# A change to a kernel

A Trainium2 kernel in raw Bass. Each change is traced through the code before it is run; then its result is given, and at the end why.

## The inputs

From the reference program:

~~~python
D_MODEL = 1024
BATCH = 1
SEQ = 512
DEPTH = 2
GRID_W = 64
N_HEADS = 16
N_KV_HEADS = 4
HEAD_DIM = D_MODEL // N_HEADS
GROUP = N_HEADS // N_KV_HEADS
Q_BLOCK = 128
ROPE_THETA = 10000.0
ATTN_QKV = N_HEADS * HEAD_DIM + 2 * N_KV_HEADS * HEAD_DIM
GLA_HEADS = 4
GLA_DK = D_MODEL // 2 // GLA_HEADS
GLA_DV = D_MODEL // GLA_HEADS
GLA_QK = GLA_HEADS * GLA_DK
GLA_V = GLA_HEADS * GLA_DV
GATE_RANK = 16
GATE_TAU = 16.0
GLA_CHUNK = 64
GLA_IN = 2 * GLA_QK + 2 * GLA_V + 2 * GATE_RANK
D_FF = 4 * D_MODEL
N_MIXERS = 2
N_ATTN = (DEPTH + 1) // 2
N_GLA = DEPTH // 2
EPS = 1e-6
DEPTH_2 = 1
CHUNK = 64
HEAD_DIM_2 = 64
A_HEADS = 4
A_LEFT_CHUNKS = 8
A_MAX_REL = 128
B_HEADS = 4
C_HEADS = 4
IDX_HEADS = 4
IDX_DIM = 64
TOPK_MAX = 256
N_BRANCH = 3
MIX_W = 256
D_FF_2 = 2816
CONV_W = 3
NEG = -1e30
N_IN = sum(COL_SIZES)
_drawn_inputs = setup_inputs
def setup_inputs(seed=0):
    out = dict(first_inputs(seed))
    for name, value in second_inputs(seed + 1).items():
        if name != "x":
            out[name + "_2"] = value
    return out
def setup_inputs(seed=0):
    import zlib
    import numpy as np
    out = dict(_drawn_inputs(seed))
    spreads = {}
    factors = {'attn_q_norm': 5.477,
     'attn_k_norm': 5.869,
     'b_ada_2': 2.711,
     'b_gate_2': 27.701,
     'rel_table_2': 4.588,
     'conv_b_2': 8.0,
     'gla_b_gate': 2.755}
    for name, (base, spread) in spreads.items():
        noise = np.random.default_rng([zlib.crc32(name.encode()), seed]).standard_normal(out[name].shape)
        drawn = base * np.exp(spread * noise) if base else spread * noise
        out[name] = __import__('jax').numpy.asarray(drawn.astype(out[name].dtype))
    for name, factor in factors.items():
        out[name] = (out[name] * factor).astype(out[name].dtype)
    return out
~~~

## The kernel

This version passes the check below. Parts that the changes do not touch are left out, as marked.

~~~python
from contextlib import ExitStack
import numpy as np
import concourse.bass as bass
import concourse.mybir as mybir
F32 = mybir.dt.float32
F32R = mybir.dt.float32r
ALU = mybir.AluOpType
ACT = mybir.ActivationFunctionType
AX = mybir.AxisListType.X
P = 128
S = 512
D = 1024
KT = D // P
# ... lines 14 to 44 left out
PRM = {}
# ... lines 46 to 55 left out
def build(nc, xT_d, wb_d, ada_d, prm_d, con_d, rope_d, gup_d, rel_d, sel_d, out_d):
    with ExitStack() as ctx:
        def sb(name, shape, dt=F32, scope=ctx):
            return scope.enter_context(nc.sbuf_tensor(name, shape, dt))
        def sem(name):
            return ctx.enter_context(nc.semaphore(name))
# ... lines 62 to 76 left out
        ones = sb("ones", [P, P])
        modT = sb("modT", [P, 48])
        gain2 = sb("gain2", [P, 4, KT])
        sq = sb("sq", [P, 2, 1024])
        with ExitStack() as scope:
            cum2 = sb("cum2", [P, S], F32R, scope)
        rstd = sb("rstd", [P, S])
        identr = sb("identr", [P, P], F32R)
        ps = ctx.enter_context(nc.psum_tensor("ps", [P, 8, S], F32))
        trow = sq[:].rearrange("p a (b s) -> p (a b) s", s=S)
# ... lines 87 to 89 left out
        def mat(at):
            return con[:, at:at + P]
# ... lines 92 to 145 left out
        ff = scoped([
            ("y", [P, KT, S], F32), ("f_hi", [P, 2, 2, S], F32R), ("f_lo", [P, 2, 2, S], F32R),
            ("f_c", [P, 2, 1024], F32), ("f_r", [P, 2, 1024], F32), ("f_prm", [P, 2, 8], F32)])
        y = ff["y"]
        x_in = [sem(f"x_in{c}") for c in range(4)]
        prm_in, con_in, rope_in, rope2_in, gup_in = map(sem, ("prm_in", "con_in", "rope_in", "rope2_in", "gup_in"))
        ones_set, ident_set = sem("ones_set"), sem("ident_set")
        w_in = [sem("w_in0"), sem("w_in1")]
        hi_done, split_done = sem("hi_done"), sem("split_done")
        block_done = sem("block_done")
        n_sq, n_ssq, n_std, n_fold = sem("n_sq"), sem("n_ssq"), sem("n_std"), sem("n_folded")
        n_row, n_hi, n_app, n_gained = sem("n_row"), sem("n_hi"), sem("n_app"), sem("n_gained")
        chain = sem("dve_chain")
        achain = sem("act_chain")
        out_st = sem("out_st")
# ... lines 161 to 169 left out
        def split_hi(act, b, slot):
            act.wait_ge(w_in[slot], _land(b, slot))
            if not (isinstance(b, int) and b < 2):
                act.wait_ge(block_done, b - 1)
            act.activation(w_hi[:, slot], w_raw[:, slot], ACT.Copy).then_inc(hi_done, 1)
# ... lines 175 to 179 left out
        def quarter_hi(act, b, slot, i):
            if i == 0:
                act.wait_ge(w_in[slot], _land(b, slot))
                act.wait_ge(block_done, b - 1)
            w = slice(512 * i, 512 * i + 512)
            ins = act.activation(w_hi[:, slot, w], w_raw[:, slot, w], ACT.Copy)
# ... lines 186 to 204 left out
        def wtile(slot, at):
            return w_hi[:, slot, at:at + P], w_lo[:, slot, at:at + P]
        def pe_block(pe, b, slot, hh, pair, rows=None, ntiles=2, each=None, tiles=range(KT)):
            pe.wait_ge(split_done, b + 1)
            for k in tiles:
                if rows is not None:
                    pe.wait_ge(n_app, rows + k + 1)
# ... lines 212 to 216 left out
            return last.then_inc(block_done, 1) if KT - 1 in tiles else last
        def pe_token_block(pe, b, slot, pair, width=256, count=True, after=None):
# ... lines 219 to 229 left out
            return last.then_inc(block_done, 1) if count else last
        two = lambda ap: ap.rearrange("p (a s) -> p a s", a=2)
        def pair_(i):
            return ps[:, 2 * i:2 * i + 2, :]
        HH = (h_hi, h_lo)
        def squares(n):
            return {5: mx["x_sq"], 7: ff["f_c"]}.get(n, sq)
        G_ROOT, G_BOTH = con[:, IDENT + 80:IDENT + 88], con[:, IDENT + 88:IDENT + 96]
# ... lines 238 to 240 left out
        def ssq_before(n):
            return sum(1 if i in WHOLE else 2 if i in FOLDED else 4 for i in range(n))
        def folds_before(n):
            return sum(4 if i in WHOLE else 2 for i in FOLDED if i < n)
        def square_slot(n, j):
            return min(j, 1) if n in FOLDED else j % 2
        APART = (2, 4, 8)
        n_half = sem("n_half")
        def third_square(n):
            return (ff["f_r"][:, 1] if n == 8 else ml["m_r"][:, 0]).rearrange("p (a s) -> p a s", a=2)
        def act_square(act, n, j, src):
            if n in APART and j >= 2:
                if j == 3:
                    act.wait_ge(n_fold, folds_before(n) + 1)
                to = third_square(n) if j == 2 else two(sq[:, 1])
                for i in range(2):
                    scale = G_ROOT[:, 2 * j + i:2 * j + i + 1] if n == 4 else 1.0
                    ins = act.activation(to[:, i, :], src[:, 2 * j + i, :], ACT.Square, scale=scale)
                    if j == 3 and i == 0:
                        ins.then_inc(n_half, 1)
                ins.then_inc(n_sq, 1)
                return
            if j >= 2 and n in FOLDED:
                act.wait_ge(n_fold, folds_before(n) + j - 1)
            elif j >= 2:
                act.wait_ge(n_ssq, ssq_before(n) + j - 1)
            elif n in (5, 7):
                act.wait_ge(n_app, 8 * (n - 1))
            elif n > 0:
                act.wait_ge(n_app, 8 * n)
            to = squares(n)[:, square_slot(n, j)].rearrange("p (a s) -> p a s", a=2)
            if n == 4:
                for i in range(2):
                    ins = act.activation(to[:, i, :], src[:, 2 * j + i, :], ACT.Square, scale=G_ROOT[:, 2 * j + i:2 * j + i + 1])
            else:
                ins = act.activation(to, src[:, 2 * j:2 * j + 2, :], ACT.Square)
            ins.then_inc(n_sq, 1)
        def pe_ssq(pe, n, j, bank):
            folded = n in FOLDED
            if folded and j < 2:
                return
            if n in WHOLE:
                if j == 3:
# ... lines 284 to 297 stand in the diff
        def pool_fold(pool, n, js=None):
            for j in js or ((1,) if n in APART else (1, 2, 3) if n in WHOLE else (1, 2)):
                pool.wait_ge(n_sq, 4 * n + j + 1)
                if j >= 2:
                    pool.wait_ge(n_fold, folds_before(n) + j - 1)
                pool.tensor_tensor(squares(n)[:, 0], squares(n)[:, 0], squares(n)[:, 1], ALU.add).then_inc(n_fold, 1)
            if n in WHOLE and j == 3:
                pool.wait_ge(n_fold, folds_before(n) + 3)
                half = squares(n)[:, 0]
                pool.tensor_tensor(half[:, 0:S], half[:, 0:S], half[:, S:2 * S], ALU.add).then_inc(n_fold, 1)
        def dve_fold(dve, n):
            dve.wait_ge(n_sq, 4 * n + 3)
            dve.wait_ge(n_fold, folds_before(n) + 1)
            dve.tensor_tensor(two(sq[:, 0]), two(sq[:, 0]), third_square(n), ALU.add).then_inc(n_fold, 1)
        def act_std(act, n, bank):
            act.wait_ge(n_ssq, ssq_before(n + 1))
            to = X_R4[:] if n == 5 else rstd[:]
            alink(act, act.activation(to, ps[:, bank, :], ACT.Ln, bias=EPS2 if n == 4 else pc("eps"), scale=1.0 / D))
            act.activation(to, to, ACT.Exp, scale=-0.5).then_inc(n_std, 1)
        def dve_rstd(dve, n):
            dve.wait_ge(n_std, n + 1)
        def act_norm_h(act, n, m, bank, shift=None):
            act_std(act, n, bank)
            for k in range(KT):
                act.wait_ge(n_row, 8 * m + k + 1)
                if shift is None:
                    act.activation(h_hi[:, k, :], trow[:, k % 4], ACT.Copy).then_inc(n_hi, 1)
                else:
                    act.activation(h_hi[:, k, :], trow[:, k % 4], ACT.Identity, bias=shift[:, k:k + 1]).then_inc(n_hi, 1)
        def dve_norm_h(dve, n, m, gain, shift=None):
            dve_rstd(dve, n)
            for k in range(KT + 1):
                if k < KT:
                    if k >= 4:
                        dve.wait_ge(n_app, 8 * n + k - 3)
                    dve.scalar_tensor_tensor(out=trow[:, k % 4], in0=x[:, k, :], scalar=gain[:, k:k + 1], in1=rstd[:],
                                             op0=ALU.mult, op1=ALU.mult).then_inc(n_row, 1)
                if k >= 1:
# ... lines 336 to 339 left out
                    if shift is None:
                        dve.tensor_tensor(h_lo[:, i, :], trow[:, i % 4], hi, ALU.subtract).then_inc(n_app, 1)
                    else:
                        dve.scalar_tensor_tensor(out=h_lo[:, i, :], in0=trow[:, i % 4], scalar=shift[:, i:i + 1], in1=hi,
                                                 op0=ALU.add, op1=ALU.subtract).then_inc(n_app, 1)
        def dve_norm_x(dve, n, gain, k):
            if k == 0:
                dve_rstd(dve, n)
            dve.scalar_tensor_tensor(out=x[:, k, :], in0=x[:, k, :], scalar=gain[:, k:k + 1], in1=X_R4[:],
                                     op0=ALU.mult, op1=ALU.mult).then_inc(n_app, 1)
        def both_gains_dve(dve):
            gf = pc("final", 0, KT)
            dve.memset(EPS2, EPS * EPS)
            dve.tensor_tensor(G_ROOT, gf, gf, ALU.mult)
            dve.tensor_tensor(G_BOTH, gf, gain2[:, 0, :], ALU.mult).then_inc(g_both, 1)
            dve.wait_ge(g_both, 1)
        def both_gains_act(act):
            act.wait_ge(g_both, 1)
# ... lines 358 to 377 stand in the diff
                act.activation(ml["m_xhi"][:, k, :], x[:, k, :], ACT.Copy, scale=pc("norm_mlp", 8 * i + k)).then_inc(n_gained, 1)
        def mlp_lo(dve, i, j):
            for k in (2 * j, 2 * j + 1):
                dve.wait_ge(n_gained, 8 * i + k + 1)
                dve.scalar_tensor_tensor(out=ml["m_xlo"][:, k, :], in0=x[:, k, :], scalar=pc("norm_mlp", 8 * i + k),
                                         in1=ml["m_xhi"][:, k, :].bitcast(F32), op0=ALU.mult, op1=ALU.subtract).then_inc(n_app, 1)
        def proj_pair(i, j):
            return 3 if j == 0 else j % 2
        def pe_proj(pe, i, b0, hh, n, bank, each, tiles=range(KT)):
            for j in range(4):
                b = b0 + j
                if j >= 2:
                    pe.wait_ge(proj_ev, 4 * i + j - 1)
                pe_block(pe, b, b % 2, hh, proj_pair(i, j), each=each if j == 0 else None, tiles=tiles if j == 0 else range(KT))
                if j >= 1 and i == 2:
                    pe_ssq(pe, n, j - 1, bank)
            if i == 2:
                pe_ssq(pe, n, 3, bank)
        def act_proj(act, i, b0, n, src, bank):
            for j in range(4):
# ... lines 398 to 407 stand in the diff
            for j in range(4):
                b = b0 + j
                dve.wait_ge(block_done, b + 1)
                d = dst[:, 2 * j:2 * j + 2, :]
                if add:
                    dve.tensor_tensor(d, d, pair_(proj_pair(i, j)), ALU.add).then_inc(proj_ev, 1)
                    dve.wait_ge(proj_ev, 4 * i + j + 1)
                    mlp_lo(dve, i, j)
                else:
                    dve.tensor_copy(d, pair_(proj_pair(i, j))).then_inc(proj_ev, 1)
                if j < 3:
                    next_lo(dve, b + 2, b % 2)
        a_raw, a_aux, a_rs, a_rows, a_qhi, a_ready, a_vset, a_v_in, a_dup = map(sem, (
            "a_raw", "a_aux", "a_rs_s", "a_rows", "a_qhi", "a_ready", "a_vset", "a_v_in", "a_dup"))
        a_swap = (sem("a_swapped0"), sem("a_swapped1"))
        a_S, a_top, a_exp, a_T, a_pt, a_PV, a_ln, a_inv_s, a_on, a_oh, a_ol = map(sem, (
            "a_scores", "a_max", "a_exp", "a_turned", "a_p_turned", "a_pv", "a_ln", "a_inv_s", "a_o_norm", "a_o_hi", "a_o_lo"))
        V_BLOCK, LAST = 4, 4
        BLOCK_OF = (0, 1, 2, 3, 5)
        twice_row = lambda row: row.unsqueeze(1).to_broadcast([P, 2, S])
        NU = 4 * 16
# ... lines 429 to 432 left out
        def a_pair(j):
            return pair_((j + 1) % 2)
# ... lines 435 to 440 left out
        def attn_pe(pe):
# ... lines 442 to 450 left out
            for j in range(N_QKV):
# ... lines 452 to 456 left out
                elif j == 0 or j > V_BLOCK:
# ... lines 458 to 478 left out
            def turn(u):
# ... lines 480 to 485 left out
                for c in range(TT):
                    w = slice(c * P, (c + 1) * P)
                    last = pe.transpose(ps[:, 2 + u % 2, w], trow[:, u % 4, w], identr[:].bitcast(F32))
# ... lines 489 to 500 left out
            def project(tiles):
                pe_block(pe, B_WO0, B_WO0 % 2, a_out, proj_pair(0, 0), each=lambda k: pe.wait_ge(a_ol, k + 1), tiles=tiles)
# ... lines 503 to 515 left out
        def attn_act(act):
            def evacuate(a):
                j = BLOCK_OF[a]
                act.wait_ge(block_done, B_QKV + j + 1)
# ... lines 520 to 523 left out
                act.activation(two(at_["a_sq"][:]), a_pair(j), ACT.Square)
                act.activation(two(at_["a_g"][:, a % 2]), a_pair(j), ACT.Copy, scale=pc("kg" if a == 0 else "qg")).then_inc(a_raw, 1)
            def root(a):
# ... lines 527 to 529 left out
                at = 0 if a == LAST else 4
                alink(act, act.activation(two(at_["a_rs"][:]), ps[:, at:at + 2, :], ACT.Ln, bias=pc("eps"), scale=1.0 / HD))
                act.activation(at_["a_rs"][:], at_["a_rs"][:], ACT.Exp, scale=-0.5).then_inc(a_rs, 1)
            def q_hi(a):
                act.wait_ge(a_rows, a + 1)
                for r in range(2):
                    dst = kv_heads("a_kh", r)[own[r]] if a == 0 else a_q2[own[r], 2 * a - 2:2 * a, r, :]
                    act.activation(dst, two(at_["a_rot"][own[r], a % 2]), ACT.Copy).then_inc(a_qhi, 1)
            def take_v():
                act.wait_ge(block_done, B_QKV + V_BLOCK + 1)
                act.wait_ge(a_vset, 1)
                for r in range(2):
                    act.activation(v_heads("a_v", r), v_tokens(r), ACT.Copy).then_inc(a_v_in, 1)
# ... lines 543 to 551 left out
            def probs(u):
# ... lines 553 to 555 left out
                act.activation(trow[:, u % 4], ps[:, 4 + u % 4, :], ACT.Exp, bias=at_["a_nmax"][:, u:u + 1]).then_inc(a_exp, 1)
            def inverse(h):
# ... lines 558 to 563 left out
                act.activation(inv, inv, ACT.Exp, scale=-1.0).then_inc(a_inv_s, 1)
            def out_hi(t):
                act.wait_ge(a_on, 2 * t + 2)
                act.activation(a_q2[:, t, 0, :], at_["a_o"][:, t % 2, :], ACT.Copy).then_inc(a_oh, 1)
# ... lines 568 to 582 left out
        def attn_dve(dve):
            def cosine(a):
# ... lines 585 to 589 left out
                dve.tensor_tensor(two(at_["a_rot"][:, a % 2]), two(at_["a_g"][:, a % 2]), twice_row(at_["a_cos"][:]), ALU.mult)
            def sine(a):
                dve.wait_ge(a_swap[a % 2], 64 * (a // 2 + 1))
                sw = two(at_["a_sw"][:, a % 2])
                link(dve, dve.tensor_tensor(sw, sw, twice_row(at_["a_sin"][:]), ALU.mult))
            def rotated(a):
                rot = at_["a_rot"][:, a % 2]
                link(dve, dve.tensor_tensor(rot, rot, at_["a_sw"][:, a % 2], ALU.add))
            def rooted(a):
                rot = at_["a_rot"][:, a % 2]
                dve.wait_ge(a_rs, a + 1)
                dve.scalar_tensor_tensor(out=rot, in0=rot, scalar=1.0 if a == 0 else HD ** -0.5,
                                         in1=at_["a_rs"][:], op0=ALU.mult, op1=ALU.mult).then_inc(a_rows, 1)
            def low(a, r):
# ... lines 604 to 606 left out
                rot = two(at_["a_rot"][own[r], a % 2])
                if a == 0:
                    ins = dve.tensor_tensor(kv_heads("a_kl", r)[own[r]], rot, kv_heads("a_kh", r)[own[r]].bitcast(F32), ALU.subtract)
                else:
                    at = slice(2 * a - 2, 2 * a)
                    ins = dve.tensor_tensor(a_q2[own[1 - r], at, r, :], rot, a_q2[own[r], at, r, :].bitcast(F32), ALU.subtract)
# ... lines 613 to 634 left out
            def normed(h):
# ... lines 636 to 639 left out
                dve.tensor_tensor(at_["a_o"][own[r], t % 2, :], ps[own[r], r, :], at_["a_inv"][own[r]], ALU.mult).then_inc(a_on, 1)
# ... lines 641 to 659 left out
        def attn_pool(pool):
            pool.memset(at_["a_v"][:], 1.0).then_inc(a_vset, 1)
            def swap(a):
# ... lines 663 to 665 left out
                for i in range(4):
                    to, of = slice(32 * i, 32 * i + 32), slice(32 * (i ^ 1), 32 * (i ^ 1) + 32)
                    pool.dma_start(at_["a_sw"][to, a % 2], at_["a_g"][of, a % 2]).then_inc(a_swap[a % 2], 16)
# ... lines 669 to 680 left out
        m_relu, m_hi, m_lo, m_out, m_add = map(sem, ("m_relu", "m_hi_s", "m_lo_s", "m_out", "m_add"))
# ... lines 682 to 686 left out
        def mlp_out(pe, i, u, par, b, slot, after=None):
# ... lines 688 to 690 left out
            for q in range(4):
# ... lines 692 to 697 left out
                last.then_inc(m_out if q < 3 else block_done, 1)
                if after is not None:
                    after(q)
        def mlp_pe(pe, i, b0, n, after_norm=None):
            mlp_in(pe, i, 0, 0, b0, b0 % 2, rows=8 * (n - 1), each=lambda k: pe.wait_ge(proj_ev, 4 * i + 3) if k == 0 else None)
# ... lines 703 to 720 left out
        def mlp_act_in(act, i, u, par, b, slot, more=True):
            c = MLP_UNITS * i + u
            act.wait_ge(block_done, b + 1)
            split_hi(act, b + 2, slot)
            act.wait_ge(m_relu, c + 1)
            r = two(ml["m_r"][:, par])
            act.activation(ml["m_hi"][:, par], r, ACT.Square)
            act.activation(r, r, ACT.Square).then_inc(m_hi, 1)
# ... lines 729 to 746 left out
        def mlp_dve_add(dve, i, u, q, b):
# ... lines 748 to 750 left out
            else:
                dve.wait_ge(block_done, b + 1)
# ... lines 753 to 755 left out
            dve.tensor_tensor(xd, xd, pair_(2 + q % 2), ALU.add).then_inc(m_add, 1)
        def mlp_dve_in(dve, i, u, par, b, slot, prev=True):
            c = MLP_UNITS * i + u
            dve.wait_ge(block_done, b + 1)
            r = ml["m_r"][:, par]
            if isinstance(u, int) and u == 0:
                dve.wait_ge(n_std, 2 * i + 2)
            if not (isinstance(u, int) and i == 0 and u < 2):
                dve.wait_ge(m_lo, c - 1)
            dve.scalar_tensor_tensor(out=two(r), in0=pair_(par), scalar=0.0, in1=rstd[:].unsqueeze(1).to_broadcast([P, 2, S]),
                                     op0=ALU.max, op1=ALU.mult).then_inc(m_relu, 1)
# ... lines 767 to 793 left out
        g_ev, g_ev2, g_log, g_xr, g_x2, g_b, g_e1, g_e2, g_qk = map(sem, (
            "g_ev", "g_ev2", "g_logits", "g_x_ready", "g_soft", "g_cum", "g_exp", "g_expn", "g_qk"))
        g_aT, g_ac, g_qi, g_am, g_kd, g_kT, g_kc, g_ckv, g_st, g_O, g_sq, g_ss, g_rt, g_oh, g_ol, g_row = map(sem, (
            "g_aT", "g_a_copied", "g_q_inter", "g_a_masked", "g_kd_s", "g_kT", "g_kt_s", "g_ckv", "g_states", "g_O", "g_sq",
            "g_ss", "g_root", "g_o_hi", "g_o_lo", "g_row"))
        g_or = sem("g_o_rooted")
# ... lines 800 to 812 left out
        def gla_pe(pe, b0, rows):
# ... lines 814 to 822 left out
            def within(h):
                for d in range(2):
                    e, bank = 2 * h + d, half_of(h) + 2 * d
# ... lines 826 to 858 left out
            for h in range(GLA_H):
# ... lines 860 to 867 left out
                bank = half_of(h)
# ... lines 869 to 890 left out
            pe_block(pe, B_WO1, B_WO1 % 2, HH, proj_pair(1, 0), each=lambda k: pe.wait_ge(g_ol, k + 1), tiles=range(2))
            sums(GLA_H - 1)
        def gla_act(act, b0):
# ... lines 894 to 905 left out
            def exps(d):
                act.wait_ge(g_b, d + 1)
                act.activation(gl["g_dec"][:, d], gl["g_tot"][:], ACT.Exp, scale=INV_TAU)
                act.activation(gl["g_x"][:], gl["g_t"][:], ACT.Exp, scale=INV_TAU).then_inc(g_e1, 1)
                act.wait_ge(g_e1, d + 1)
                act.activation(gl["g_t"][:], gl["g_t"][:], ACT.Exp, scale=-INV_TAU).then_inc(g_e2, 1)
            def turned(h):
                for d in range(2):
# ... lines 914 to 916 left out
                    act.activation(gl["g_kt"][:, d], ps[:, half_of(h) + 2 * d + 1, :].rearrange("p (t k) -> p t k", t=TT), ACT.Copy).then_inc(g_kc, 1)
            for j in range(N_GLA):
                b = b0 + j
                act.wait_ge(block_done, b + 1)
                if j == 0:
                    act.activation(gl["g_z"][:], ps[0:32, 0, :], ACT.Copy).then_inc(g_ev, 1)
                elif j < 5:
                    t, i = ("g_q", 2 * (j - 1)) if j < 3 else ("g_k", 2 * (j - 3))
                    act.activation(gl[t][:, 0, i:i + 2, :], pair_(j % 2), ACT.Copy, scale=GLA_DK ** -0.5 if j < 3 else 1.0).then_inc(g_ev, 1)
                elif j < 9:
                    c = 256 * (j - 5)
                    act.activation(gl["g_v"][:, :, c:c + 256], pair_(j % 2).rearrange("p a (b n) -> p (a b) n", n=256), ACT.Copy).then_inc(g_ev, 1)
                else:
                    i = 2 * (j - 9)
                    act.activation(gl["g_r"][:, i:i + 2, :], pair_(j % 2), ACT.Silu).then_inc(g_ev, 1)
# ... lines 932 to 943 left out
            for h in range(GLA_H):
                act.wait_ge(g_O, h + 1)
                if h == 0:
                    act.wait_ge(n_app, 8 * 3)
                else:
                    act.wait_ge(g_ss, h)
                act.activation(two(sq[:, 0]), ps[:, half_of(h):half_of(h) + 2, :], ACT.Square).then_inc(g_sq, 1)
# ... lines 951 to 960 left out
        def gla_dve(dve, b0):
# ... lines 962 to 1019 left out
            def states(h, d):
                prev = None
                for i, n in enumerate(chunks_of(d)):
                    to = n + 1 if d == 0 else n - 1
# ... lines 1024 to 1306 left out
        def mix_act(act, b0):
            def tokens(pair, n0, n1):
                return pair_(pair).rearrange("p a (b n) -> p (a b) n", n=256)[:, :, n0:n1]
            def raw(a, j, pair):
                act.wait_ge(block_done, b0 + j + 1)
                if a >= 1:
                    act.wait_ge(x_rot, a)
                act.activation(two(mx["x_g"][:]), pair_(pair), ACT.Copy).then_inc(x_raw, 1)
            def keys(i, pair, r):
                act.activation(by_parity("b_k2", r)[own[r]], pair_(pair)[own[r]], ACT.Copy).then_inc(x_khi, 1)
            def queries(i, pair, r):
                act.activation(by_parity("b_q2", r)[own[r]], pair_(pair)[own[r]], ACT.Copy, scale=HD ** -0.5).then_inc(x_qhi, 1)
            def values_of(pair):
# ... lines 1320 to 1322 left out
                for r in range(2):
                    act.activation(dst[:, :, :, r, 64 * r:64 * r + 64], src[:, :, :, r, :], ACT.Copy).then_inc(x_v, 1)
# ... lines 1325 to 1328 left out
            act.activation(mx["c_kh"][:], two(mx["x_rot"][:])[:, 0:1, :], ACT.Copy).then_inc(c_hi, 1)
            act.wait_ge(block_done, b0 + 3)
            act.activation(F_LOG, ps[0:4, 6, :], ACT.Identity, bias=pc("b_forget")[0:4]).then_inc(f_raw, 1)
            act.activation(C_WI, tokens(0, 132, 136), ACT.Copy, scale=0.5).then_inc(x_wi, 1)
# ... lines 1333 to 1342 left out
            for i, (qt, h) in enumerate(SCORES):
# ... lines 1344 to 1347 left out
                act.activation(trow[:, i % 3, 0:n], ps[:, 4 + i % 4, 0:n], ACT.Relu, scale=HD ** -0.5).then_inc(i_relu, 1)
# ... lines 1349 to 1351 left out
            act.activation(BIAS_HI, BIAS_RAW, ACT.Copy).then_inc(x_bhi, 1)
            act.wait_ge(block_done, b0 + 5)
# ... lines 1354 to 1356 left out
            act.wait_ge(block_done, b0 + 6)
# ... lines 1358 to 1360 left out
            act.wait_ge(block_done, b0 + 7)
# ... lines 1362 to 1369 left out
            def turned(u):
# ... lines 1371 to 1374 left out
                act.activation(x_pt[:, u % 2, 0:n], ps[:, 3, 0:n], ACT.Copy).then_inc(X_pt, 1)
            def inverse(g):
# ... lines 1377 to 1383 left out
                act.activation(inv, inv, ACT.Exp, scale=-1.0).then_inc(X_inv, 1)
            def out_hi(pair):
                act.wait_ge(X_on, 2 * pair + 2)
                act.activation(mx["x_yhi"][:, y_tile(pair), :], mx["x_o"][:, pair % 2, :], ACT.Copy).then_inc(X_oh, 1)
            def take(i, half):
                b = b0 + FIRST_FILL + i
                if half == 0:
                    act.wait_ge(block_done, b + 1)
# ... lines 1392 to 1412 left out
            for s in range(X_UNITS + 4):
                if s < X_UNITS:
                    probs(s)
                if s == 1:
                    act.wait_ge(x_rot, 3)
                    for r in range(2):
                        act.activation(by_parity("c_q2", r)[own[r]], two(mx["x_rot"][own[r]]), ACT.Copy, scale=HD ** -0.5).then_inc(c_hi, 1)
# ... lines 1420 to 1431 left out
        def mix_dve(dve, b0):
            def rope(a):
# ... lines 1434 to 1448 left out
                if a == 0:
                    dve.tensor_tensor(rot[:, 0, :], rot[:, 0, :], g[:, 0, :], ALU.add)
                    dve.tensor_tensor(mx["x_ki"][:, 0, :], rot[:, 1, :], g[:, 1, :], ALU.add).then_inc(x_rot, 1)
# ... lines 1452 to 1455 left out
                elif a == 1:
                    dve.tensor_tensor(mx["x_qi"][:], rot, g, ALU.add).then_inc(x_rot, 1)
                else:
                    dve.tensor_tensor(rot, rot, g, ALU.add).then_inc(x_rot, 1)
            def c_queries_lo():
                dve.wait_ge(x_rot, 3)
                for r in range(2):
                    dve.wait_ge(c_hi, r + 2)
                    dve.scalar_tensor_tensor(out=by_parity("c_q2", r)[own[1 - r]], in0=two(mx["x_rot"][own[r]]), scalar=HD ** -0.5,
                                             in1=by_parity("c_q2", r)[own[r]].bitcast(F32), op0=ALU.mult, op1=ALU.subtract).then_inc(c_lo, 1)
# ... lines 1466 to 1487 left out
            def index_scores():
                dve.wait_ge(x_wi, 1)
                for i, (qt, h) in enumerate(SCORES):
# ... lines 1491 to 1494 left out
                    if h == 0:
                        dve.tensor_scalar(sc, trow[:, i % 3, 0:n], w, None, ALU.mult).then_inc(i_acc, 1)
                    else:
                        dve.scalar_tensor_tensor(out=sc, in0=trow[:, i % 3, 0:n], scalar=w, in1=sc, op0=ALU.mult, op1=ALU.add).then_inc(i_acc, 1)
# ... lines 1499 to 1501 left out
            def top_k(r0, r1):
                for r in range(r0, r1):
                    at = [0, 0]
                    for i, qt in enumerate(TURNS[r]):
                        dve.max(X_M8[:, 8 * i:8 * i + 8], mask_of(qt)).then_inc(chain, 1)
                        links["d"] += 1
                        at[i] = links["d"]
                    for i, qt in enumerate(TURNS[r]):
                        dve.wait_ge(chain, at[i])
# ... lines 1511 to 1513 left out
                    for qt in TURNS[r]:
                        if sum(turn.count(qt) for turn in TURNS[:r + 1]) == TOPK // 8:
                            dve.tensor_scalar(mask_r(qt), mask_of(qt), TAKEN, NEG, ALU.not_equal, ALU.mult).then_inc(m_set, 1)
            def keys_lo(i, pair, r):
                dve.wait_ge(x_khi, 2 * i + r + 1)
                dve.tensor_tensor(by_parity("b_kl", r)[own[r]], pair_(pair)[own[r]], by_parity("b_k2", r)[own[r]].bitcast(F32), ALU.subtract).then_inc(x_klo, 1)
            def queries_lo(i, pair, r):
                dve.wait_ge(x_qhi, 2 * i + r + 1)
                dve.scalar_tensor_tensor(out=by_parity("b_q2", r)[own[1 - r]], in0=pair_(pair)[own[r]], scalar=HD ** -0.5,
                                         in1=by_parity("b_q2", r)[own[r]].bitcast(F32), op0=ALU.mult, op1=ALU.subtract).then_inc(x_qlo, 1)
# ... lines 1524 to 1543 left out
            def normed(g):
# ... lines 1545 to 1547 left out
                dve.tensor_tensor(o, ps[own[r], 6 + r, :], o, ALU.mult).then_inc(X_on, 1)
# ... lines 1549 to 1565 left out
        def mix_pool(pool, b0):
# ... lines 1567 to 1571 left out
            def swap(a):
# ... lines 1573 to 1576 left out
                elif a == 2:
                    pool.wait_ge(x_rot, 2)
                for i in range(4):
                    to, of = slice(32 * i, 32 * i + 32), slice(32 * (i ^ 1), 32 * (i ^ 1) + 32)
                    pool.dma_start(mx["x_rot"][to], mx["x_g"][of]).then_inc(x_swap, 16)
# ... lines 1582 to 1592 left out
            pool.wait_ge(block_done, b0)
# ... lines 1594 to 1608 left out
            for i in range(2):
                g = mx["x_g"][:, i * S:(i + 1) * S]
                ins = pool.tensor_tensor(g, g, mx["x_cos"][:], ALU.mult)
# ... lines 1612 to 1631 left out
        def merge_pe(pe, b0):
            def gate(p, br, b):
                pe_block(pe, b, b % 2, HH, LATE_GATES[p, br])
            def branch(p, b, free):
                pe.wait_ge(split_done, b + 1)
                for br in range(3):
# ... lines 1638 to 1642 left out
                    last.then_inc(t_br if br < 2 else block_done, 1)
# ... lines 1644 to 1660 left out
        def merge_act(act, b0):
# ... lines 1662 to 1666 left out
            def gate(p, br, b):
                act.wait_ge(block_done, b + 1)
# ... lines 1669 to 1673 left out
            def merged(p):
                act.wait_ge(t_sum, p + 1)
                act.activation(mx["x_mhi"][:, 2 * p:2 * p + 2, :], two(mx["x_m"][:, p % 2]), ACT.Copy).then_inc(t_hi, 1)
# ... lines 1677 to 1696 left out
        def merge_dve(dve, b0):
            def merge(p):
                m = mx["x_m"][:, p % 2]
                for br in range(3):
                    if br < 2:
                        dve.wait_ge(t_br, 2 * p + br + 1)
                    else:
                        dve.wait_ge(block_done, b0 + (1, 3, 5, 9)[p] + 1)
# ... lines 1705 to 1710 left out
                    dve.tensor_tensor(two(out), two(g), pair_(BRANCH_PAIR[p][br]), ALU.mult).then_inc(t_use, 1)
                    dve.wait_ge(t_use, 3 * p + br + 1)
                    if br >= 1:
                        ins = dve.tensor_tensor(m, m, g, ALU.add)
# ... lines 1715 to 1717 left out
            def low(p):
                dve.wait_ge(t_sum, p + 1)
                dve.wait_ge(t_hi, p + 1)
                dve.tensor_tensor(mx["x_mlo"][:, 2 * p:2 * p + 2, :], two(mx["x_m"][:, p % 2]), mx["x_mhi"][:, 2 * p:2 * p + 2, :].bitcast(F32),
# ... lines 1722 to 1742 left out
        f_pr, f_ce, f_t1, f_conv, f_ge, f_gm, f_hs, f_ls, f_out, f_add, y_zero = map(sem, (
# ... lines 1744 to 1749 left out
        def ffn_down(pe, u, b, slot, after=None):
            pe.wait_ge(f_ls, u + 1)
            pe.wait_ge(split_done, b + 1)
            for q in range(4):
                if not (isinstance(u, int) and u == 0 and q < 2):
                    pe.wait_ge(f_add, u * 4 + (q - 1))
                for k in range(2):
                    for n in range(2):
                        last = three(pe, ps[:, 4 + 2 * (q % 2) + n, :], wtile(slot, k * 1024 + (2 * q + n) * P),
                                     (ff["f_hi"][:, f_par(u), k, :], ff["f_lo"][:, f_par(u), k, :]), k == 0, k == 1)
                last.then_inc(f_out if q < 3 else block_done, 1)
# ... lines 1761 to 1781 left out
        def ffn_act(act, b0, n):
            def unit(u, b, d, first=False, last=False):
                slot = (b0 if first else b0 + 3 * d - 1) % 2
                p_ = d % 2
                act.wait_ge(block_done, b + 1)
# ... lines 1787 to 1789 left out
                for i in range(2):
                    ins = act.activation(ff["f_c"][:, p_, i * S:(i + 1) * S], ps[:, i, :], ACT.Identity,
                                         bias=ff["f_prm"][:, p_, 4 * i + 3:4 * i + 4], scale=ff["f_prm"][:, p_, 4 * i + 2:4 * i + 3])
# ... lines 1793 to 1795 left out
                act.activation(ff["f_c"][:, p_], ff["f_c"][:, p_], ACT.Gelu_apprx_tanh).then_inc(f_ge, 1)
                split_hi(act, b + 3, 1 - slot)
                act.wait_ge(f_gm, u + 1)
                act.activation(ff["f_hi"][:, p_], two(ff["f_r"][:, p_]), ACT.Copy).then_inc(f_hs, 1)
                if not first and not last:
                    split_hi(act, b + 4, slot)
            unit(0, b0, 0, first=True)
            unit(1, b0 + 2, 1)
            with act.Fori(0, LOOPED // 2) as it:
                for d in (2, 3):
                    unit(it * 2 + d, it * 6 + (b0 + 3 * d - 1), d)
            u = FFN_UNITS - 1
            unit(u, b0 + 3 * u - 1, u, last=True)
            act.preload_act_table_set("natural_log_exp_and_others")
# ... lines 1810 to 1815 stand in the diff
                src = prm[:, at + 8 * u:at + 8 * u + 8] if isinstance(u, int) else prm[:, bass.ds(u * 8 + at, 8)]
                dve.tensor_scalar(ff["f_prm"][:, d % 2, :], src, 1.0, None, ALU.mult).then_inc(f_pr, 1)
            def add(u, q, b):
                if q < 3:
                    dve.wait_ge(f_out, u * 3 + (q + 1))
                else:
                    dve.wait_ge(block_done, b + 1)
                if not (isinstance(u, int) and u == 0):
                    dve.wait_ge(f_add, u * 4 + (q - 3))
                yd = y[:, 2 * q:2 * q + 2, :]
                dve.tensor_tensor(yd, yd, pair_(2 + q % 2), ALU.add).then_inc(f_add, 1)
            def unit(u, b, d, first=False, last=False):
# ... lines 1828 to 1830 left out
                for tap, shift, s_ in ((1, 1, f_t1), (0, 2, f_conv)):
                    for i in range(2):
                        c = ff["f_c"][:, p_, i * S + shift:(i + 1) * S]
                        ins = dve.scalar_tensor_tensor(out=c, in0=ps[:, i, 0:S - shift], scalar=ff["f_prm"][:, p_, 4 * i + tap:4 * i + tap + 1],
                                                       in1=c, op0=ALU.mult, op1=ALU.add)
# ... lines 1836 to 1841 left out
                dve.wait_ge(block_done, b + 2)
# ... lines 1843 to 1845 left out
                dve.tensor_tensor(two(ff["f_r"][:, p_]), two(ff["f_c"][:, p_]), pair_(1), ALU.mult).then_inc(f_gm, 1)
                if not first:
                    add(u - 1, 0, b + 2)
                split_lo(dve, b + 3, 1 - slot)
                if not first:
                    add(u - 1, 1, b + 2)
                dve.wait_ge(f_hs, u + 1)
                dve.wait_ge(f_gm, u + 1)
                dve.tensor_tensor(ff["f_lo"][:, p_], two(ff["f_r"][:, p_]), ff["f_hi"][:, p_].bitcast(F32), ALU.subtract).then_inc(f_ls, 1)
                if not first:
                    add(u - 1, 2, b + 2)
                    add(u - 1, 3, b + 2)
                    if not last:
# ... lines 1859 to 1864 stand in the diff
            unit(1, b0 + 2, 1)
            with dve.Fori(0, LOOPED // 2) as it:
                for d in (2, 3):
                    unit(it * 2 + d, it * 6 + (b0 + 3 * d - 1), d)
# ... lines 1869 to 1876 stand in the diff
                act.wait_ge(n_app, 8 * (n - 1) + 2 * j + 2)
                act_square(act, n, j, src)
        def pe_sums(pe, n, bank):
            for j in range(4):
                pe_ssq(pe, n, j, bank)
        env = dict(locals())
        block = ctx.enter_context(nc.Block())
        program(nc, block, env)
def program(nc, block, e):
    x, out_d = e["x"], e["out_d"]
    gain = lambda name, i: e["prm"][:, PRM[name] + 8 * i:PRM[name] + 8 * i + 8]
    shift = lambda i: e["modT"][:, 24 * i:24 * i + 8]
    @block.sync
    def _(sp):
        xt = e["xT_d"].rearrange("(k p) s -> p k s", p=P)
        sp.dma_start(e["prm"][:], e["prm_d"]).then_inc(e["prm_in"], 16)
        for c in range(4):
            sp.dma_start(x[:, 2 * c:2 * c + 2, :], xt[:, 2 * c:2 * c + 2, :]).then_inc(e["x_in"][c], 16)
        for b in range(2):
            sp.dma_start(e["w_raw"][:, b], e["wb_d"][b]).then_inc(e["w_in"][b], 16)
        sp.dma_start(e["con"][:], e["con_d"]).then_inc(e["con_in"], 16)
        sp.dma_start(e["at_"]["a_cos"][:], e["rope_d"][0]).then_inc(e["rope_in"], 16)
        sp.dma_start(e["at_"]["a_sin"][:], e["rope_d"][1]).then_inc(e["rope_in"], 16)
        def load(b, slot):
            sp.wait_ge(e["split_done"], b - 1)
            sp.dma_start(e["w_raw"][:, slot], e["wb_d"][b]).then_inc(e["w_in"][slot], 16)
        def loads(b0, b1):
            with sp.Fori(0, (b1 - b0) // 2) as it:
# ... lines 1905 to 1910 left out
        sp.wait_ge(e["m_add"], 4 * MLP_UNITS)
        sp.wait_ge(e["ada_sum"], 1)
        sp.dma_start(e["gl"]["g_up"][:], e["gup_d"]).then_inc(e["gup_in"], 16)
        loads(B_GLA + 2, B_MLP1 + 2)
        loads(B_MLP1 + 2, B_MIX + 2)
        sp.wait_ge(e["n_app"], 40)
        sp.wait_ge(e["ada_sum"], 2)
        sp.dma_start(e["mx"]["x_cos"][:], e["rope_d"][2]).then_inc(e["rope2_in"], 16)
        sp.dma_start(e["mx"]["x_sin"][:], e["rope_d"][3]).then_inc(e["rope2_in"], 16)
        sp.dma_start(e["BIAS_RAW"], e["rel_d"]).then_inc(e["bias_in"], 16)
        sp.dma_start(e["SEL"], e["sel_d"]).then_inc(e["sel_in"], 16)
# ... lines 1922 to 1931 stand in the diff
        e["attn_pool"](pool)
        e["pool_fold"](pool, 1)
        pool.wait_ge(e["block_done"], B_MLP0)
        e["ada_pool"](pool, 0)
        e["pool_fold"](pool, 2)
        e["gla_pool"](pool)
        pool.wait_ge(e["g_ol"], 8)
        e["pool_fold"](pool, 3)
        e["ada_pool"](pool, 1)
# ... lines 1941 to 1947 stand in the diff
        act.activation(e["cact"], e["cact"], ACT.Silu).then_inc(e["c_set"], 1)
        act.preload_act_table_set("natural_log_exp_and_others")
        for j in range(4):
            act.wait_ge(e["x_in"][j], 16)
            e["act_square"](act, 0, j, x)
        e["split_hi"](act, 0, 0)
        e["act_norm_h"](act, 0, 0, 2)
        e["split_hi"](act, 1, 1)
# ... lines 1956 to 1962 left out
        e["act_std"](act, 3, 6)
        e["both_gains_act"](act)
        e["mlp_act"](act, 1, B_MLP1, 4)
        e["act_norm_h"](act, 4, 2, 2, shift(0))
        e["renorm_squares"](act, 5, x)
        e["mix_act"](act, B_MIX)
        e["merge_act"](act, B_MERGE)
        act.preload_act_table_set("natural_log_exp_and_others")
# ... lines 1971 to 1977 stand in the diff
    @block.vector
    def _(dve):
        e["split_lo"](dve, 0, 0)
        for j in range(4):
            dve.wait_ge(e["x_in"][j], 16)
        e["dve_norm_h"](dve, 0, 0, gain("norm_mix", 0))
        e["split_lo"](dve, 1, 1)
        dve.wait_ge(e["con_in"], 16)
# ... lines 1986 to 1990 left out
        e["dve_norm_h"](dve, 2, 1, gain("norm_mix", 1))
# ... lines 1992 to 2002 left out
        e["dve_norm_add"](dve, 6, e["gain2"][:, 1])
        e["split_lo"](dve, B_FFN + 1, (B_FFN + 1) % 2)
        e["dve_norm_h"](dve, 7, 3, e["gain2"][:, 2], shift(1))
        e["ffn_dve"](dve, B_FFN)
        e["dve_norm_add"](dve, 8, e["gain2"][:, 3])
    @block.tensor
    def _(pe):
        pe.wait_ge(e["ones_set"], 1)
        e["pe_sums"](pe, 0, 2)
        e["attn_pe"](pe)
        e["pe_proj"](pe, 0, B_WO0, e["a_out"], 1, 6, lambda k: pe.wait_ge(e["a_ol"], k + 1), tiles=(KT - 1,))
        e["mlp_pe"](pe, 0, B_MLP0, 2)
        e["ada_pe"](pe, 0, 1)
        e["gla_pe"](pe, B_GLA, 16)
        e["pe_proj"](pe, 1, B_WO1, e["HH"], 3, 6, lambda k: pe.wait_ge(e["g_ol"], k + 1), tiles=range(2, KT))
        e["mlp_pe"](pe, 1, B_MLP1, 4)
        e["ada_pe"](pe, 1, 1)
# ... lines 2020 to 2026 stand in the diff
def pack_wide(w):
    return w.reshape(2, P, 1024).transpose(1, 0, 2).reshape(P, 2048)
def columns(v):
    return v.reshape(-1, P).T
ROPE_ORDER = np.arange(64).reshape(2, 2, 16).transpose(1, 0, 2).reshape(-1)
def zeros(*shape):
    return np.zeros(shape, np.float32)
# ... lines 2034 to 2087 left out
def constants():
# ... lines 2089 to 2092 left out
    for at, half in ((ROT_A, 16), (ROT_B, 32)):
        for m in range(P):
            if m % (2 * half) < half:
                con[m + half, at + m] = -1.0
            else:
                con[m - half, at + m] = 1.0
# ... lines 2099 to 2139 left out
~~~

## The check

Each version is built for the chip and then run in the instruction-level simulator with its race detector on. The run must end, and the outputs must be finite and agree with the reference within bounds. A version can fail by a data race, a semaphore race, a deadlock, NaN or inf, wrong values, a read of memory that it has not written, or a refusal by the build. The simulator fills memory that was never written with NaN and refuses most reads of bytes that still belong to an earlier tile.

## Change 1, to the kernel above

~~~diff
--- before.py
+++ after.py
@@ -284,14 +284,25 @@
                     pe.wait_ge(n_fold, folds_before(n) + 4)
                     pe.matmul(ps[:, bank, :], ones[:], squares(n)[:, 0, 0:S], start=True, stop=True).then_inc(n_ssq, 1)
                 return
+            if n == 8 and j == 2:
+                pe.wait_ge(n_fold, folds_before(n) + 1)
+                for i in range(2):
+                    pe.matmul(ps[:, bank, :], ones[:], sq[:, 0, i * S:(i + 1) * S], start=i == 0, stop=False)
+                pe.wait_ge(n_sq, 4 * n + 3)
+                for i in range(2):
+                    last = pe.matmul(ps[:, bank, :], ones[:], third_square(n)[:, i, :], start=False, stop=False)
+                last.then_inc(n_ssq, 1)
+                return
             if folded and j == 2:
                 pe.wait_ge(n_fold, folds_before(n) + 2)
-            elif not (n in APART and j == 3):
+            elif not ((n in APART or n == 6) and j == 3):
                 pe.wait_ge(n_sq, 4 * n + j + 1)
             slot = j - 2 if folded else j % 2
             for i in range(2):
                 if n in APART and j == 3:
                     pe.wait_ge(*((n_half, APART.index(n) + 1) if i == 0 else (n_sq, 4 * n + 4)))
+                elif n == 6 and j == 3:
+                    pe.wait_ge(*((n_half6, 1) if i == 0 else (n_sq, 4 * n + 4)))
                 last = pe.matmul(ps[:, bank, :], ones[:], squares(n)[:, slot, i * S:(i + 1) * S],
                                  start=(j == (2 if folded else 0) and i == 0), stop=(j == 3 and i == 1))
             last.then_inc(n_ssq, 1)
@@ -358,20 +369,55 @@
             alink(act, act.activation(G_ROOT, G_ROOT, ACT.Ln, bias=pc("eps")))
             alink(act, act.activation(G_ROOT, G_ROOT, ACT.Exp, scale=0.5))
         g_both = sem("g_both")
+        y_row, y_gained, y_rooted, n_pooled, n_half6, n_half7 = map(sem, (
+            "y_row", "y_gained", "y_rooted", "n_pooled", "n_half6", "n_half7"))
+        ynorms = {6: 0, 8: 1}
+        def act_gained(act, n, gain):
+            act.wait_ge(n_sq, 4 * n + 1)
+            for k in range(2):
+                act.activation(y[:, k, :], y[:, k, :], ACT.Copy, scale=gain[:, k:k + 1]).then_inc(y_gained, 1)
+        def pool_norm_add(pool, n):
+            at = 2 * ynorms[n]
+            pool.wait_ge(n_std, n + 1)
+            for k in range(2):
+                pool.wait_ge(y_gained, at + k + 1)
+                pool.tensor_tensor(y[:, k, :], y[:, k, :], rstd[:], ALU.mult).then_inc(y_rooted, 1)
+                pool.wait_ge(y_rooted, at + k + 1)
+                pool.tensor_tensor(x[:, k, :], x[:, k, :], y[:, k, :], ALU.add).then_inc(n_pooled, 1)
         def dve_norm_add(dve, n, gain):
             dve_rstd(dve, n)
-            for k in range(KT + 1):
+            for k in range(2, KT + 1):
                 if k < KT:
-                    if k >= 4:
-                        dve.wait_ge(n_app, 8 * n + k - 3)
+                    if k >= 6:
+                        dve.wait_ge(n_app, 8 * n + k - 5)
                     dve.scalar_tensor_tensor(out=trow[:, k % 4], in0=y[:, k, :], scalar=gain[:, k:k + 1], in1=rstd[:],
                                              op0=ALU.mult, op1=ALU.mult).then_inc(y_row, 1)
-                if k >= 1:
+                if k >= 3:
                     i = k - 1
-                    dve.wait_ge(y_row, 8 * ynorms[n] + i + 1)
-                    dve.tensor_tensor(x[:, i, :], x[:, i, :], trow[:, i % 4], ALU.add).then_inc(n_app, 1)
-        y_row = sem("y_row")
-        ynorms = {6: 0, 8: 1}
+                    dve.wait_ge(y_row, 6 * ynorms[n] + i - 1)
+                    dve.tensor_tensor(x[:, i, :], x[:, i, :], trow[:, i % 4], ALU.add).then_inc(n_app, 1 if i < 6 else 2)
+        ORDER7 = (1, 2, 0, 3)
+        def act_squares7(act):
+            to = lambda i: two(ff["f_c"][:, i % 2])
+            for i, j in enumerate(ORDER7):
+                if i >= 2:
+                    act.wait_ge(n_ssq, ssq_before(7) + i - 1)
+                if j == 0:
+                    act.wait_ge(n_pooled, 2)
+                else:
+                    act.wait_ge(n_app, 8 * 6 + 2 * j)
+                if j < 3:
+                    act.activation(to(i), x[:, 2 * j:2 * j + 2, :], ACT.Square).then_inc(n_sq, 1)
+                else:
+                    act.activation(to(i)[:, 0, :], x[:, 6, :], ACT.Square).then_inc(n_half7, 1)
+                    act.wait_ge(n_app, 8 * 7)
+                    act.activation(to(i)[:, 1, :], x[:, 7, :], ACT.Square).then_inc(n_sq, 1)
+        def pe_sums7(pe, bank):
+            for i in range(4):
+                for r in range(2):
+                    pe.wait_ge(*((n_half7, 1) if i == 3 and r == 0 else (n_sq, 4 * 7 + i + 1)))
+                    last = pe.matmul(ps[:, bank, :], ones[:], ff["f_c"][:, i % 2, r * S:(r + 1) * S], start=i == 0 and r == 0, stop=i == 3 and r == 1)
+                last.then_inc(n_ssq, 1)
         proj_ev = sem("proj_ev")
         def mlp_hi(act, i, j):
             for k in (2 * j, 2 * j + 1):
@@ -398,10 +444,18 @@
                 b = b0 + j
                 if j < 3:
                     next_hi(act, b + 2, b % 2)
+                if i == 2 and j == 3:
+                    act.wait_ge(n_fold, folds_before(n) + 2)
+                    act.wait_ge(block_done, b + 1)
+                    for r in range(2):
+                        act.activation(sq[:, 1, r * S:(r + 1) * S], ps[:, 2 * proj_pair(i, j) + r, :], ACT.Square).then_inc(n_half6 if r == 0 else n_sq, 1)
+                    continue
                 act.wait_ge(proj_ev, 4 * i + j + 1)
                 if i < 2:
                     mlp_hi(act, i, j)
                 act_square(act, n, j, src)
+                if i == 2 and j == 0:
+                    act_gained(act, n, gain2[:, 1])
                 if j == 3 and i < 2:
                     next_hi(act, b + 2, b % 2)
         def dve_proj(dve, i, b0, dst, add):
@@ -1810,6 +1864,8 @@
             for q in range(4):
                 act.wait_ge(f_add, 4 * u + q + 1)
                 act_square(act, n, q, y)
+                if q == 0:
+                    act_gained(act, n, gain2[:, 3])
         def ffn_dve(dve, b0):
             def params(u, d):
                 at = PRM["conv"]
@@ -1859,6 +1915,7 @@
                         split_lo(dve, b + 4, slot)
             params(0, 0)
             dve.wait_ge(f_pr, 1)
+            dve.wait_ge(n_pooled, 2)
             dve.memset(y[:], 0.0).then_inc(y_zero, 1)
             dve.wait_ge(y_zero, 1)
             unit(0, b0, 0, first=True)
@@ -1869,8 +1926,6 @@
             u = FFN_UNITS - 1
             unit(u, b0 + 3 * u - 1, u, last=True)
             for q in range(4):
-                if q == 3:
-                    dve_fold(dve, 8)
                 add(u, q, b0 + 3 * u + 2)
         def renorm_squares(act, n, src):
             for j in range(4):
@@ -1922,10 +1977,10 @@
         loads(B_MIX + 2, B_FFN + 2)
         loads(B_FFN + 2, N_BLOCKS)
         od = out_d.rearrange("(k p) s -> p k s", p=P)
-        for j in range(4):
-            sp.wait_ge(e["n_app"], 8 * 8 + 2 * j + 2)
-            sp.dma_start(od[:, 2 * j:2 * j + 2, :], x[:, 2 * j:2 * j + 2, :]).then_inc(e["out_st"], 16)
-        sp.wait_ge(e["out_st"], 64)
+        for k, n, done, count in ((2, 2, "n_app", 66), (4, 2, "n_app", 68), (0, 2, "n_pooled", 4), (6, 1, "n_app", 70), (7, 1, "n_app", 72)):
+            sp.wait_ge(e[done], count)
+            sp.dma_start(od[:, k:k + n, :], x[:, k:k + n, :]).then_inc(e["out_st"], 16)
+        sp.wait_ge(e["out_st"], 80)
     @block.gpsimd
     def _(pool):
         pool.memset(e["ones"][:], 1.0).then_inc(e["ones_set"], 1)
@@ -1941,7 +1996,9 @@
         e["pool_fold"](pool, 4)
         e["mix_pool"](pool, B_MIX)
         e["pool_fold"](pool, 6)
+        e["pool_norm_add"](pool, 6)
         e["pool_fold"](pool, 8)
+        e["pool_norm_add"](pool, 8)
     @block.scalar
     def _(act):
         act.wait_ge(e["prm_in"], 16)
@@ -1971,7 +2028,7 @@
         e["act_proj"](act, 2, B_WOUT, 6, e["y"], 6)
         e["act_std"](act, 6, 6)
         e["split_hi"](act, B_FFN + 1, (B_FFN + 1) % 2)
-        e["renorm_squares"](act, 7, x)
+        e["act_squares7"](act)
         e["act_norm_h"](act, 7, 3, 2, shift(1))
         e["ffn_act"](act, B_FFN, 8)
         e["act_std"](act, 8, 2)
@@ -2020,7 +2077,7 @@
         e["mix_pe"](pe, B_MIX)
         e["merge_pe"](pe, B_MERGE)
         e["pe_proj"](pe, 2, B_WOUT, (e["mx"]["x_mhi"], e["mx"]["x_mlo"]), 6, 6, lambda k: pe.wait_ge(e["t_lo"], k // 2 + 1))
-        e["pe_sums"](pe, 7, 2)
+        e["pe_sums7"](pe, 2)
         e["ffn_pe"](pe, B_FFN, 8)
 def pack_block(w):
     return w.reshape(KT, P, 256).transpose(1, 0, 2).reshape(P, 2048)
~~~

### Trace

1. The hunks in order.
- `pe_ssq`: new branch for n=8, j=2 (reads `sq[:,0]` and `third_square(8)` = `f_r[:,1]`). For n=6, j=3 it waits on `n_half6` and `n_sq`.
- New semaphores, `act_gained`, `pool_norm_add`. `dve_norm_add` runs k=2..8, the last two adds raising `n_app` by 2. New `act_squares7`, `pe_sums7`.
- `act_proj`: at i=2, j=3 ACT squares banks 2 and 3 straight into `sq[:,1]`. `act_gained` follows j=0.
- `ffn_act`: `act_gained` after q=0. `ffn_dve`: wait `n_pooled` 2 before the memset of `y`, and `dve_fold(8)` goes.
- SP: five output stores, total 80. Pool, ACT and PE programs call the new helpers.

2. n=8 sums. Pool folds once because 8 is in `APART`. PE waits `folds_before(8) + 1` and multiplies both halves of `sq[:,0]` with `start=i == 0`. After `n_sq` 35 it adds the two halves of `f_r[:,1]`, `stop=False`. At j=3 start is false and slot is 1; the waits are `n_half` 3 and `n_sq` 36, and stop falls on the last matmul. All four pair sums enter once and `n_ssq` rises by two, as `ssq_before` counts for a folded norm. Does the lost fold starve a wait? `act_square` j=3 waits only `folds_before(n) + 1`, which Pool gives after reading `sq[:,1]`. No later norm counts folds. Closed.

3. Is `f_r[:,1]` free? There are 2816/256 = 11 units and the last has parity 0. The square written there was already placed there, and PE reads it only after `n_sq` 35. DVE does not write `f_r` afterwards. Closed.

4. n=6, j=3. ACT waits `folds_before(6) + 2`, so Pool has read `sq[:,1]` for the last time. That fold needs `n_sq` 27, raised by ACT's j=2 square, which precedes this wait in ACT's queue; no cycle. Half 0 raises `n_half6` to 1 and half 1 raises `n_sq` to 28. PE reads half 0 on `n_half6` and half 1 on 28. The squares come from PSUM values identical to the copied `y`. Closed for values.

5. That branch drops the wait on `proj_ev` 12. Who now orders DVE's write of `y[:,6:8]` with DVE's own read at k=6? The Trainium skill's VectorE page warns that DRAIN alone does not make such a read safe. At k=6 the code waits `dve.wait_ge(n_app, 8 * n + k - 5)`, that is 49, raised by the add of i=2, a later instruction on the same strict FIFO engine. Even k=3 follows a `y_row` wait. The kernel relies on this cumulative completion in `both_gains_dve`, where one increment covers several writes. Closed by the wait at 49.

6. PSUM banks 2 and 3 at n=6, j=3. `proj_pair(2,3)` is 1. ACT reads `ps[:, 2 + r, :]` after `block_done` b+1, and DVE runs `dve.tensor_copy(d, pair_(...))` after the same count. Nothing orders the two reads. The skill's PSUM page says two engines reading one bank and quadrant together raise a collision on silicon, reads against reads included. There is no byte hazard: both only read. Whether the detector treats two reads as a bank conflict is not shown by the code. Where `keys` and `keys_lo` overlap, they use different partition halves, so they settle nothing. This stays a real risk.

7. Who overwrites bank 2 next? `pe_sums7` waits `n_sq` 29, and ACT's first square waited `n_app` 50, raised by DVE after its copy. ACT's reads precede on its own queue. Ordered.

8. `dve_norm_add` counts. At n=6 the base is 48: i=2 gives 49, then 50, 51, 52, then 54 and 56. `y_row` waits are 6·0+i−1 = 1..6, and for n=8 they are 7..12. Slot reuse: k=6 overwrites `trow[2]`, read by i=2 (49), and k=7 waits 50. At n=8 the counts are 65, 66, 67, 68, 70, 72. All DVE and ACT users of later multiples of 8 stay aligned. The increment of 2 is unusual: the skill says compute semaphores increment by 1, while `then_inc` takes a count. A refusal is possible but not shown.

9. `act_squares7`. i=0, j=1 waits 50 (x2, x3 done). i=1, j=2 waits 52. i=2 waits one `n_ssq`, then `n_pooled` 2, and reuses `f_c[:,0]`. i=3 waits the second `n_ssq`, then `n_app` 54 for x6 and 56 for x7. PE waits `n_sq` 29, 30, 31, then `n_half7` 1 and `n_sq` 32. Start only on the first matmul, stop on the last, four increments. No `pool_fold(7)` appears and the old loop used the unfolded path, so four matches. Pool's adds need `n_std` 7, `y_gained` and Pool's own `y_rooted`, the first two given before ACT reaches this wait; no deadlock.

10. `act_gained`. It waits `n_sq` 25 (33 for n=8), so the square of `y[:,0:2]` has finished before the in-place scale. DVE's write of those rows is behind `proj_ev` 9 or `f_add` 41. DVE no longer reads k=0,1. `gain2[:,1]` and `gain2[:,3]` are written in left-out lines, long used by DVE at this stage.

11. `pool_norm_add`. Waits: `y_gained` 1, 2 then 3, 4; `y_rooted` 1..4 before each dependent add; `n_pooled` ends at 2 and 4. Operands are all SBUF, legal for Pool. `rstd` is rewritten by `act_std(7)`, behind ACT's wait on `n_pooled` 2. `x[:,0:2]` is next read by DVE behind `n_std` 8, which follows that same wait. The memset of `y` waits `n_pooled` 2. Closed.

12. Output stores: 66 covers x2, x3; 68 covers x4, x5; `n_pooled` 4 covers x0, x1; 70 and 72 cover x6 and x7. Eight rows once each, and 5·16 = 80.

13. Weighing. Sums, counts, buffer reuse and final stores all close. The riskiest access is ACT's direct read of banks 2 and 3 beside DVE's copy: its data are complete by `act.wait_ge(block_done, b + 1)`, and both sides only read, but a bank check counting reads would report it. Next comes the increment of 2. No certain failure was found, so the forecast is a pass with the bank conflict as the main doubt.

Verdict before the run: it passes the check (chance of passing: 66 in 100).

### Result

The version failed with a data race.

~~~text
PsumBankConflict: PSUM bank conflict (core 0): Activation READ(ps) and the earlier DVE READ(ps) both use PSUM bank 2, partitions 0-31, and nothing orders them: the earlier instruction is DVE instruction #876 and engine Activation is only synchronized with DVE instructions through #874.
Prior Instruction I-4848 : DVE TensorCopy wait:S[block_done]>=121 out=[dt.float32@y_set+3072:[[4096, 128], [1, 1024]]] in=[dt.float32@ps_set+1024:[[4096, 128], [1, 1024]]]  update:S[proj_ev]++1
Current Instruction I-2978 : ACT Activation wait:S[block_done]>=121 out=[dt.float32@sq_set+1024:[[2048, 128], [1, 512]]] in=[dt.float32@ps_set+1024:[[4096, 128], [1, 512]], 0, 1, 0] func=ActivationFunctionType.Square  update:S[n_half6]++1
~~~

## Trying a fix

Step 6 found this: Activation I-2978 squares `ps` bank 2 and DVE I-4848 copies it, both waiting only for `block_done` 121. A repair can order the two reads. Making the copy wait for `n_sq` 28 keeps the square's early start; restoring `proj_ev` 12 would lose it.

~~~diff
--- before.py
+++ after.py
@@ -469,4 +469,6 @@
                     mlp_lo(dve, i, j)
                 else:
+                    if i == 2 and j == 3:
+                        dve.wait_ge(n_sq, 4 * 6 + 4)
                     dve.tensor_copy(d, pair_(proj_pair(i, j))).then_inc(proj_ev, 1)
                 if j < 3:
~~~

The second half's square raises `n_sq` to 28 after both ACT reads, so DVE's copy of banks 2 and 3 follows them. No cycle appears: ACT needs `block_done` 121 and a fold fed by `n_sq` 27, whose square needs only the previous copy. DVE's later read of `y[:, 6]` still rests on its wait at 49. The main doubt is a second fault elsewhere in the large change. Chance of passing: 79 in 100.

The patched version passed the check.

The run confirms that `n_sq` 28 before DVE's copy removes the conflict; the patched version was not run on a chip. It cures the fault and keeps the direct read of `ps`. It gives up the overlap of copy and squares, even in different banks.

Two uses of "only" are false. ACT also waits for `folds_before(n) + 2`, not "only for `block_done` 121". The j=2 square, said to need "only the previous copy", also waits in `act_square`.

## Why change 1 failed

The deciding rule is in the message and on the Trainium skill's PSUM page: two engines may not be in one bank and quadrant at once, reads included. Before the change, `act.wait_ge(proj_ev, 4 * i + j + 1)` held the ACT until the copy had finished, and the ACT read `y` instead.

A chip would be harmed too if the reads overlap: the PSUM page measured read against read raising `PSUM_COLLISION`, with wrong data for the readers. This kernel was not run on one.

The trace in hindsight. Step 6 found the exact pair and cited the rule, then left it as "Whether the detector treats two reads as a bank conflict is not shown by the code". The check's list names a data race but not a PSUM bank conflict; it is the result that reports the bank conflict as a data race. The PSUM page already includes reads against reads, so the forecast should have leaned to a failure. Step 13 then ranked this as a doubt and said "No certain failure was found". Step 4's "Closed for values" looked only at the numbers.

Step 8's doubt about the increment of 2 did not come true: the line with `.then_inc(n_app, 1 if i < 6 else 2)` stands unchanged in the patched version, so the build accepts it.

Step 5's "Even k=3 follows a `y_row` wait" is false of the read of `y`: in `dve_norm_add` the `scalar_tensor_tensor` of k=3 is issued before that pass reaches its `y_row` wait, so the first such read behind one is that of k=4. The wait at 49 before k=6, on which the step rests, does hold.

Step 7 names `n_app` 50 correctly as ordering the next user of bank 2.

To carry over. When a change lets an engine read PSUM directly instead of an SBUF copy, check that its read is ordered against every other engine's access to the same bank and quadrant, the copy included, even where both only read.
